# A change to a kernel

A Trainium2 kernel in raw Bass. Each change is traced through the code before it is run; then its result is given, and at the end why.

## The inputs

From the reference program:

~~~python
D_MODEL = 1024
BATCH = 1
SEQ = 256
DEPTH = 1
D_RNN = D_MODEL
RNN_HEADS = 8
RNN_BLOCK = D_RNN // RNN_HEADS
RNN_CONV = 4
RG_C = 8.0
ATT_HEADS = 8
HEAD_DIM = 128
ATT_WIDTH = ATT_HEADS * HEAD_DIM
Q_BLOCK = 128
D_FF = 3 * D_MODEL
FFN_CONV = 3
EPS = 1e-6
IN_SPLITS = (D_RNN, D_RNN, ATT_WIDTH, ATT_WIDTH, ATT_WIDTH, D_MODEL, D_MODEL)
D_IN = sum(IN_SPLITS)
MLA_HEADS = 8
MLA_Q_RANK = 256
MLA_KV_RANK = 128
MLA_NOPE = 64
MLA_ROPE = 32
MLA_V = 64
ROPE_THETA = 10000.0
DSA_HEADS = 8
DSA_KV_HEADS = 2
DSA_HEAD_DIM = 64
IDX_HEADS = 8
IDX_DIM = 32
IDX_TOPK_MAX = 256
N_EXPERTS = 32
TOP_K = 4
D_EXPERT = D_MODEL
SWIGLU_ALPHA = 1.702
SWIGLU_LIMIT = 7.0
NORM_EPS = 1e-6
NEG_INF = -1e30
MOE_BLOCK = 128
MIX_WIDTH = MLA_HEADS * MLA_V + DSA_HEADS * DSA_HEAD_DIM
IN_WIDTH = sum(IN_SPLITS_2)
_drawn_inputs = setup_inputs
def setup_inputs(seed=0):
    out = dict(first_inputs(seed))
    for name, value in second_inputs(seed + 1).items():
        if name != "x":
            out[name + "_2"] = value
    return out
def setup_inputs(seed=0):
    import zlib
    import numpy as np
    out = dict(_drawn_inputs(seed))
    spreads = {}
    factors = {'conv_b': 4.135,
     'rg_ba': 8.0,
     'rg_bx': 8.0,
     'q_norm_g': 5.075,
     'k_norm_g': 5.896,
     'ffn_conv_b': 4.924,
     'b_ada_2': 3.201,
     'g_pre_mix_2': 4.492,
     'g_post_mix_2': 22.261,
     'g_pre_ffn_2': 5.279,
     'g_post_ffn_2': 43.564,
     'g_q_a_2': 8.0,
     'g_kv_a_2': 8.0,
     'b_router_2': 8.0,
     'b_mlp1_2': 37.399,
     'b_mlp2_2': 64.0}
    for name, (base, spread) in spreads.items():
        noise = np.random.default_rng([zlib.crc32(name.encode()), seed]).standard_normal(out[name].shape)
        drawn = base * np.exp(spread * noise) if base else spread * noise
        out[name] = jnp.asarray(drawn.astype(out[name].dtype))
    for name, factor in factors.items():
        out[name] = (out[name] * factor).astype(out[name].dtype)
    return out
~~~

## The kernel

This version passes the check below. Parts that the changes do not touch are left out, as marked.

~~~python
from contextlib import ExitStack
import numpy as np
import concourse.bass as bass
from concourse import mybir
F32 = mybir.dt.float32
BF16 = mybir.dt.bfloat16
I32 = mybir.dt.int32
ALU = mybir.AluOpType
ACT = mybir.ActivationFunctionType
AX = mybir.AxisListType
S = 256
D = 1024
NK = 8
EPS = 1e-6
NEG = -1e30
NE = 32
CAP = 64
RING = 15
SLOT = 2048
COLS = {}
def _layout_cols():
    n = 0
    for name, w in (("c", 8), ("c2", 8), ("ada_b", 48), ("b_ada2", 48), ("norm1", 8), ("norm2", 8),
                    ("conv_w", 32), ("conv_b", 8), ("ba", 8), ("bx", 8), ("lam", 8), ("qg", 1), ("kg", 1),
                    ("fw", 144), ("fb", 48), ("pre_mix", 8), ("post_mix", 8), ("pre_ffn", 8),
                    ("post_ffn", 8), ("gq", 2), ("gkv", 1)):
        COLS[name] = (n, w)
        n += w
    return n
NCOL = _layout_cols()
CONST = {}
def _layout_consts():
    n = 0
    for name, w in (("ident", 128), ("ones", 128), ("nones", 128), ("negU", 128), ("uinc", 128), ("smask", 384),
                    ("sbias", 384), ("cbias", 384), ("iota", 256), ("freq", 1), ("sign", 1)):
        CONST[name] = (n, w)
        n += w
    return n
NCONST = _layout_consts()
def constants():
    c = np.zeros((128, NCONST), np.float32)
    def put(name, v):
        o, w = CONST[name]
        c[:, o:o + w] = v
# ... lines 45 to 60 left out
    fr = np.float32(10000.0) ** (-np.arange(half, dtype=np.float32) / np.float32(half))
# ... lines 62 to 64 left out
def two_pi_parts():
    rest = 2.0 * np.pi
    parts = []
    for _ in range(4):
        e = np.floor(np.log2(rest))
        q = 2.0 ** (e - 11)
        v = np.floor(rest / q) * q
        parts.append(float(v))
        rest -= v
    return parts
class Prog:
    ENGINES = ("pe", "act", "dve", "pool", "sp")
    def __init__(self, me, eng, semaphore):
        self.me, self.eng, self.semaphore = me, eng, semaphore
        self.new_semaphores("")
    def new_semaphores(self, suffix):
        self.sem = {e: self.semaphore("s_" + e + suffix) for e in self.ENGINES}
        self.restart()
    def restart(self):
        self.cnt = {e: 0 for e in self.ENGINES}
        self.seen = {}
    def wait(self, eng, *tokens):
        if eng != self.me:
            return
        for t in _flat(tokens):
            sem, val = (self.sem[t[0]], t[1]) if isinstance(t[0], str) else t
            if self.seen.get(id(sem), 0) < val:
                self.seen[id(sem)] = val
                self.eng.wait_ge(sem, val)
    def op(self, eng, fn, *tokens, inc=True):
        self.wait(eng, *tokens)
        if inc:
            self.cnt[eng] += 1
        if eng == self.me:
            made = fn(self.eng)
            if inc:
                made.then_inc(self.sem[eng], 1)
        return (eng, self.cnt[eng]) if inc else None
    def dma(self, eng, fn, sem, *tokens):
        self.wait(eng, *tokens)
        if eng == self.me:
            fn(self.eng).then_inc(sem, 16)
    def last(self, eng):
        return (eng, self.cnt[eng]) if self.cnt[eng] else None
    def begin_if(self, engines, load, limit):
        self.before, self.saw = dict(self.cnt), dict(self.seen)
        self.branch = ExitStack()
        if self.me in engines:
            self.branch.enter_context(self.eng.If(load(self.eng) > limit))
    def end_if(self, engines):
        self.branch.close()
        self.seen = self.saw
        if self.me in engines:
            with self.eng.Else():
                self.eng.wait_ge(self.sem[self.me], self.before[self.me])
                self.eng.sem_inc(self.sem[self.me], self.cnt[self.me] - self.before[self.me])
    def begin_loop(self, engines, load):
        self.restart()
        self.rounds = ExitStack()
        if self.me in engines:
            self.rounds.enter_context(self.eng.While(lambda: load(self.eng) > 0))
    def end_loop(self, load, clear, bar, go, again):
        if self.me == "sp":
            self.eng.wait_ge(bar, len(go))
            for s in clear:
                self.eng.sem_clear(s)
            self.eng.sem_clear(bar)
            with self.eng.If(load(self.eng) > 0):
                for dst, src, sem in again:
                    self.eng.dma_start(dst, src).then_inc(sem, 16)
            for s in go.values():
                self.eng.sem_inc(s, 1)
        elif self.me in go:
            self.eng.wait_ge(self.sem[self.me], self.cnt[self.me])
            self.eng.sem_inc(bar, 1)
            self.eng.wait_ge(go[self.me], 1)
            self.eng.sem_clear(go[self.me])
        self.rounds.close()
        self.restart()
def _flat(x):
    for t in x:
        if t is None:
            continue
        if isinstance(t, tuple):
            yield t
        else:
            yield from _flat(t)
def program(nc, a, out, stage=99):
    with ExitStack() as ctx:
        made = {}
        def sb(name, shape, dt=F32):
            if name not in made:
                made[name] = ctx.enter_context(nc.sbuf_tensor(name, shape, dt))
            return made[name]
        def psum(name):
            if name not in made:
                made[name] = ctx.enter_context(nc.psum_tensor(name, [128, 512], F32))
            return made[name]
        def sem(name):
            if name not in made:
                made[name] = ctx.enter_context(nc.semaphore(name))
            return made[name]
# ... lines 167 to 173 left out
def walk(me, eng, a, out, sb, psum, sem):
        P = Prog(me, eng, sem)
        serial = [False]
        def V(fn, *w):
            return P.op("dve", fn, P.last("dve") if serial[0] else None, *w)
        def A(fn, *w):
            return P.op("act", fn, *w)
        def G(fn, *w):
            return P.op("pool", fn, *w)
        def T(fn, *w, inc=False):
            return P.op("pe", fn, *w, inc=inc)
        ring = sb("ring", [128, RING, SLOT])
# ... lines 186 to 190 left out
        hT = sb("hT", [128, 8, 256])
        SCN = 14700
        scr = sb("scr", [128, SCN])
        B = [psum(f"bank{i}") for i in range(8)]
        def K(name, a0=0, a1=None):
            o, w = CONST[name]
            return con[:, o + a0:o + (w if a1 is None else a1)]
        def C(name, i=0, n=1):
            o, w = COLS[name]
            return col[:, o + i:o + i + n]
        used = [0]
        def carve(*dims):
            n = int(np.prod(dims))
            o = used[0]
            used[0] += n
            assert used[0] <= SCN, used[0]
            v = scr[:, o:o + n]
            if len(dims) == 2:
                v = v.rearrange("p (a b) -> p a b", a=dims[0])
            if len(dims) == 3:
                v = v.rearrange("p (a b c) -> p a b c", a=dims[0], b=dims[1])
            return v
        def fence():
            every = [P.last(e) for e in ("pe", "act", "dve", "pool")]
            for e in ("pe", "act", "dve", "pool"):
                P.wait(e, *every)
            used[0] = 0
        freed = {i: None for i in range(8)}
        turn = [0]
        pool_banks = [list(range(8))]
        def bank():
            lst = pool_banks[0]
            i = lst[turn[0] % len(lst)]
            turn[0] += 1
            return i, B[i], freed[i]
# ... lines 226 to 229 left out
        def slot_view(s, src, n):
            dst = ring[0:src.shape[0], s, 0:n]
            if len(src.shape) == 3:
                dst = dst.rearrange("p (a b) -> p a b", a=src.shape[1])
            return dst
        def load(src, n=SLOT):
            s = piece[0] % RING
            piece[0] += 1
            assert slot_free[s] is not False
            slot_use[s] += 16
            dst = slot_view(s, src, n)
            P.dma("sp", lambda e: e.dma_start(dst, src), slot_sem[s], slot_free[s])
            slot_free[s] = False
            return s, ring[:, s, 0:n], (slot_sem[s], slot_use[s])
        def done(s, token):
            slot_free[s] = token
        s_small = [sem(f"small{i}") for i in range(8)]
# ... lines 247 to 255 left out
        def rms(src, n, dim, sq, rst, width, *w):
            flat = src.rearrange("p a b -> p (a b)") if n > 1 else src
            sqf = sq.rearrange("p a b -> p (a b)") if n > 1 else sq
            t = A(lambda e: e.activation(sqf, flat, ACT.Square), *w)
            i, b, fr = bank()
            for k in range(n):
                rk = sq[:, k, :] if n > 1 else sq
                tt = T(lambda e, k=k, rk=rk: e.matmul(b[:, 0:width], K("ones"), rk, start=(k == 0), stop=(k == n - 1)),
                       t, fr, t_con, inc=(k == n - 1))
            t = A(lambda e: e.activation(rst, b[:, 0:width], ACT.Sqrt, bias=eps[:, 0:1], scale=1.0 / dim), tt, t_eps)
            freed[i] = t
            return V(lambda e: e.reciprocal(rst, rst), t)
# ... lines 268 to 270 left out
        def make_crep(src, *w):
            v = None
            for k in range(8):
                v = V(lambda e, k=k: e.tensor_scalar(crep[:, k, :], K("ones", 0, 32), src[:, k:k + 1], None, ALU.mult),
                      t_con, t_col, P.last("pe"), *w)
            return v
# ... lines 277 to 315 left out
        def tiles2(v, rhs, w, kn=8, b=None, fr=None):
            for j in range(2):
                for k in range(kn):
                    t = T(lambda e, j=j, k=k: e.matmul(b[:, 256 * j:256 * j + 256],
                                                       v[:, k * 256 + j * 128:k * 256 + j * 128 + 128],
                                                       rhs[:, k, :], start=(k == 0), stop=(k == kn - 1)),
                          fr, w, inc=(j == 1 and k == kn - 1))
            return t
# ... lines 324 to 336 left out
        def w_in(ci):
            s, v, tl = load(a["w_in"][ci])
            return s, v, tl
        def t_tile_chunk(ci):
            s, v, tl = w_in(ci)
            i, b, fr = bank()
            t = tiles2(v, hT, [tl, t_h], b=b, fr=fr)
            done(s, t)
            return i, b, t
# ... lines 346 to 409 left out
        def att2(h):
            i, b, t1 = att[h]
            w0, w1 = Wt[8][:, 0:384], Wt[9][:, 0:384]
            T(lambda e: e.matmul(b[:, 0:384], K("negU"), w1, start=False, stop=False, skip_group_check=True), t1)
            t = T(lambda e: e.matmul(b[:, 128:256], K("nones"), w1[:, 256:384], start=False, stop=True,
                                     skip_group_check=True), inc=True)
            t1 = V(lambda e: e.tensor_tensor(w0, b[:, 0:384], K("sbias"), ALU.add), t, P.last("act"))
            freed[i] = t1
            t1 = A(lambda e: e.activation(w0, w0, ACT.Exp), t1)
            att[h] = t1
        def att3(h):
            w0 = Wt[8][:, 0:384]
            i, b, fr = bank()
            T(lambda e: e.matmul(b[:, 0:256], vv[:, 0, h * 128:(h + 1) * 128], w0[:, 0:256], start=True, stop=False,
                                 skip_group_check=True), fr, att[h], t_v)
            t = T(lambda e: e.matmul(b[:, 128:256], vv[:, 1, h * 128:(h + 1) * 128], w0[:, 256:384], start=False,
                                     stop=True, skip_group_check=True), inc=True)
            t1 = V(lambda e: e.tensor_copy(qk[0][:, h, :], b[:, 0:256]), t)
            freed[i] = t1
            att[h] = t1
        def step(n):
            if n % 2 == 0:
                if n >= 2:
                    att3(n // 2 - 1)
                if n < 16:
                    att1(n // 2)
            else:
                att2(n // 2)
        def mixv(c):
            return mix[:, 2 * c:2 * c + 2, :].rearrange("p a b -> p (a b)")
# ... lines 440 to 527 left out
        t_m2 = ada(a["ada_w"], 2, 0, "ada_b", t_c)
        def project_add(w, src, t_src, blk, gate, scale=None):
            o = []
            for c in range(4):
# ... lines 532 to 541 left out
            return o
        P.wait("dve", t_m1, t_m2)
        t_x1 = project_add(a["w_out"], mix, [t_mix[c] for c in range(4)], 0, 16)
        fence()
# ... lines 546 to 614 left out
        cs = carve(256)
        dist, isc, selb = carve(384), carve(384), carve(384)
        W = [carve(512) for _ in range(6)]
# ... lines 618 to 632 left out
        t1 = V(lambda e: e.tensor_single_scalar(pci[:, 0, :], posc, 12, ALU.arith_shift_right), (s_p[1], 16))
        t1 = V(lambda e: e.tensor_single_scalar(pci[:, 1, :], posc, 4095, ALU.bitwise_and), t1)
        t = V(lambda e: e.tensor_copy(phi, pi[:, 0, :]), t)
        t = V(lambda e: e.tensor_copy(plo, pi[:, 1, :]), t)
        t1 = V(lambda e: e.tensor_copy(pcf[:, :, :], pci[:, :, :]), t1)
        for tt, o0, w in ((0, 0, 128), (1, 128, 256)):
# ... lines 639 to 644 left out
            t_dist = A(lambda e: e.activation(d, d, ACT.Abs), t2)
            P.wait("dve", t_dist)
        ang, r1, r2 = W[2][:, 0:256], W[2][:, 256:512], W[3][:, 0:256]
        r3 = W[3][:, 256:512]
        TP = two_pi_parts()
        t = V(lambda e: e.scalar_tensor_tensor(ang, phi, 4096.0, plo, ALU.mult, ALU.add), t)
        t = V(lambda e: e.tensor_scalar(ang, ang, K("freq"), None, ALU.mult), t, t_con)
        for _ in range(2):
# ... lines 653 to 666 left out
        t1 = V(lambda e: e.memset(halfpi[:, :], np.pi / 2))
        t2 = A(lambda e: e.activation(r1[64:96, :], ang[64:96, :], ACT.Abs), t)
        t2 = A(lambda e: e.activation(cs[64:96, :], r1[64:96, :], ACT.Sin, scale=-1.0, bias=halfpi[64:96, 0:1]),
               t2, t1)
        t3 = A(lambda e: e.activation(cs[96:128, :], ang[96:128, :], ACT.Sin), t)
        t_cs = V(lambda e: e.tensor_scalar(cs[96:128, :], cs[96:128, :], K("sign")[96:128, :], None, ALU.mult), t3)
        t_cs = [t_cs, t2]
        def chunk2(n):
            s, v, tl = load(a["w2in"][n])
            i, b, fr = bank()
            t = tiles2(v, hT, [tl, t_h], b=b, fr=fr)
            done(s, t)
            return i, b, t
        i, b, t = chunk2(4)
        t_qi = A(lambda e: e.activation(qi.rearrange("p a b -> p (a b)"), b[:, :], ACT.Copy), t)
        freed[i] = t_qi
        i, b, t = chunk2(5)
        t1 = A(lambda e: e.activation(ki, b[:, 0:256], ACT.Copy), t)
        t_ki = A(lambda e: e.activation(kd, b[:, 256:512], ACT.Copy), t)
        freed[i] = t_ki
        s, v, tl = load(a["wv"], 8 * 136)
        i, b, fr = bank()
        for tt in range(2):
# ... lines 690 to 697 left out
        freed[i] = t_w
# ... lines 699 to 717 left out
        def topk():
            for lo, hi in ((0, 128), (128, 384)):
                sv = isc[:, lo:hi]
                t = t_is
                for _ in range(8):
                    t = V(lambda e: e.max(m8, sv), t)
                    t = V(lambda e: e.match_replace(sv, m8, sv, -3e38), t)
            t = V(lambda e: e.tensor_scalar(selb, isc, -2e38, NEG, ALU.is_gt, ALU.mult), t)
            return V(lambda e: e.tensor_tensor(selb, selb, K("cbias"), ALU.add), t)
# ... lines 727 to 729 left out
        t1 = V(lambda e: e.tensor_copy(cqf, b[:, :]), t)
        freed[i] = t1
        t2 = rms(cq, 2, 256, W[0].rearrange("p (a b) -> p a b", a=2), W[1][:, 0:256], 256, t1)
# ... lines 733 to 736 left out
        t1 = V(lambda e: e.tensor_copy(ckv, b[:, 0:256]), t)
        t2 = V(lambda e: e.tensor_tensor(W[5][64:96, 0:256], b[64:96, 256:512], cs[64:96, :], ALU.mult), t, t_cs)
        t3 = V(lambda e: e.tensor_tensor(W[5][64:96, 256:512], b[96:128, 256:512], cs[96:128, :], ALU.mult), t)
        freed[i] = t3
        t3 = V(lambda e: e.tensor_tensor(W[5][64:96, 0:256], W[5][64:96, 0:256], W[5][64:96, 256:512], ALU.add),
               t2, t3)
        t_kr = V(lambda e: e.tensor_copy(kh[64:96, :, :],
                                         W[5][64:96, 0:256].unsqueeze(1).to_broadcast([32, 8, 256])), t3)
        t2 = rms(ckv, 1, 128, W[0][:, 0:256], W[1][:, 0:256], 256, t1, t_cq)
# ... lines 746 to 751 left out
        s, v, tl = load(a["qb"])
# ... lines 753 to 773 left out
        s, v, tl = load(a["kvb"], 1024)
# ... lines 775 to 783 left out
        for tt in range(2):
# ... lines 785 to 866 left out
        for c in range(4):
            s, v, tl = load(a["w_o"][c])
            i, b, fr = bank()
            t = tiles2(v, mix2, [tl, t_mx], b=b, fr=fr)
            done(s, t)
            t_mo = V(lambda e: e.tensor_copy(mo[:, 2 * c:2 * c + 2, :].rearrange("p a b -> p (a b)"), b[:, :]), t)
            freed[i] = t_mo
        t_r = rms(mo, 8, D, sq, W[0][:, 0:256], 256, t_mo, P.last("pe"))
        t1 = V(lambda e: e.tensor_tensor(mc[:, 8:16], modc[:, 1, 16:24], C("post_mix", 0, 8), ALU.mult))
        t2 = V(lambda e: e.tensor_tensor(mo, mo, W[0][:, 0:256].unsqueeze(1).to_broadcast([128, 8, 256]), ALU.mult),
# ... lines 877 to 885 left out
        fence()
        h4 = carve(2, 1024)
        acc = carve(2, 1024)
        lg, mk, gt, posm = carve(2, 32), carve(2, 32), carve(2, 32), carve(2, 32)
        tmp = [carve(2, 32) for _ in range(3)]
        sm = carve(32)
        mm8 = carve(2, 8)
        zer = carve(32)
        cntf = carve(32)
        gT = carve(2, 128)
        xe = [carve(512) for _ in range(3)]
        selT = [carve(256) for _ in range(3)]
        sel = [carve(2, 64) for _ in range(2)]
        selg = [carve(2, 128) for _ in range(2)]
        w0, w1, w2, aT, ysb = [carve(512) for _ in range(5)]
        b1h = carve(1024)[0:96].bitcast(BF16)
        sel96 = carve(1024)[0:96].bitcast(BF16)
        cnti = sb("cnti", [128, 33], I32)
        s_wr, v, tl = load(a["wr"], 256)
        i, b, fr = bank()
        for tt in range(2):
            for k in range(8):
                t = T(lambda e: e.matmul(b[:, 32 * tt:32 * tt + 32], hT[:, k, tt * 128:(tt + 1) * 128],
                                         v[:, k * 32:(k + 1) * 32], start=(k == 0), stop=(k == 7)),
                      fr, tl, inc=(tt == 1 and k == 7))
        done(s_wr, t)
        brt = sb("brt", [128, 32])
        P.dma("sp", lambda e: e.dma_start(brt[:, :], a["br"]), s_p[2])
# ... lines 914 to 916 left out
        freed[i] = t_lg
        t_z = V(lambda e: e.memset(zer, 0.0))
        t_g = []
        for tt in range(2):
            l = lg[:, tt, :]
# ... lines 922 to 925 left out
            t1 = V(lambda e: e.tensor_scalar(gtt, l, v4, 0.0, ALU.is_gt, ALU.add, accum_out=so[:, 0:1]), t)
            t2 = V(lambda e: e.tensor_scalar(eq, l, v4, None, ALU.is_equal), t)
            t2 = V(lambda e: e.tensor_tensor_scan(cum, eq, zer, 0.0, ALU.add, ALU.add), t2, t_z)
            t1 = V(lambda e: e.tensor_scalar(so[:, 1:2], so[:, 0:1], -1.0, 4.0, ALU.mult, ALU.add), t1)
# ... lines 930 to 937 left out
        i, b, fr = bank()
# ... lines 939 to 943 left out
        t1 = V(lambda e: e.tensor_tensor(posm, b[:, 0:64].rearrange("p (a b) -> p a b", a=2), mk, ALU.mult), t)
        t2 = V(lambda e: e.tensor_copy(cntf, b[:, 64:96]), t)
        freed[i] = t2
        t_pos = V(lambda e: e.tensor_scalar(posm, posm, -1.0, None, ALU.add), t1)
        t_ci = V(lambda e: e.tensor_copy(cnti[:, 0:32], cntf), t2)
        t_ci = V(lambda e: e.tensor_reduce(cnti[:, 32:33], cntf, AX.X, ALU.max), t2)
        for tt in range(2):
# ... lines 951 to 958 left out
        s_b2, vb2, tl = load(a["b2"], 1024)
        i, b, fr = bank()
        for tt in range(2):
# ... lines 962 to 964 left out
        freed[i] = t
        t_acc = []
        for tt in range(2):
            for q in range(2):
                i, b, fr = bank()
                t1 = T(lambda e: e.matmul(b[:, :], gT[0:32, tt, :], vb2[0:32, q * 512:(q + 1) * 512], start=True,
                                          stop=True), fr, tl, t, inc=True)
                t_acc.append(V(lambda e: e.tensor_copy(acc[:, tt, q * 512:(q + 1) * 512], b[:, :]), t1))
                freed[i] = t_acc[-1]
        done(s_b2, t1)
        s_b1, vb1, tl = load(a["b1"], 2048)
        t = tl
        for q in range(4):
            src = vb1[0:96, q * 512:(q + 1) * 512]
            fb, ff_ = w0[0:96, :], w1[0:96, :]
            hb16 = w2[0:96, 0:256].bitcast(BF16)
            dst = b1h[:, q * 512:(q + 1) * 512]
            t = V(lambda e: e.tensor_copy(hb16, src), t)
            t = V(lambda e: e.tensor_copy(dst[0:32], hb16[0:32]), t)
# ... lines 984 to 989 left out
            t = V(lambda e: e.tensor_copy(dst[64:96], ff_[64:96]), t)
        t_b1 = t
        done(s_b1, t)
        s_s, vs, tl = load(a["sel96"])
        t_s96 = V(lambda e: e.tensor_copy(sel96, vs[0:96, :]), tl)
        done(s_s, t_s96)
        fence_tokens = [P.last(e) for e in ("pe", "act", "dve")]
        for e_ in ("pe", "act", "dve"):
            P.wait(e_, fence_tokens, [freed[n] for n in range(8)])
        P.wait("sp", t_ci)
        for e_ in ("pe", "act", "dve"):
            P.wait(e_, t_ci, t_b1, t_s96, t_pos, t_g)
        serial[0] = False
        pool_banks[0] = [2, 3]
        hid = [B[0], B[1]]
        OUT = [[B[4], B[5]], [B[6], B[7]]]
        xe_free, selT_free, sel_free = [None] * 3, [None] * 3, [None] * 2
        hid_free, act_free, aT_free, y_free, w_free = [[None] for _ in range(5)]
        gathered = {}
        def gather(x, c):
            buf = 2 if c else x % 2
            i2 = c
            io = K("iota", 128 * c, 128 * c + 128)
            for tt in range(2):
                t1 = V(lambda e: e.tensor_scalar(sel[i2][:, tt, :], io[:, 0:64], posm[:, tt, x:x + 1], None,
                                                 ALU.is_equal), sel_free[i2], t_pos)
                t2 = V(lambda e: e.tensor_scalar(selg[i2][:, tt, :], io, posm[:, tt, x:x + 1], gt[:, tt, x:x + 1],
                                                 ALU.is_equal, ALU.mult), sel_free[i2], t_g)
            i, b, fr = bank()
            for k in range(8):
                for tt in range(2):
                    t = T(lambda e: e.matmul(b[:, 64 * k:64 * k + 64], h4[:, tt, k * 128:(k + 1) * 128],
                                             sel[i2][:, tt, :], start=(tt == 0), stop=(tt == 1)), fr, t1, t_h4,
                          inc=(k == 7 and tt == 1))
            t1 = A(lambda e: e.activation(xe[buf], b[:, :], ACT.Copy), t, xe_free[buf])
            freed[i] = t1
            i, b, fr = bank()
            for tt in range(2):
                t = T(lambda e: e.transpose(b[:, 128 * tt:128 * tt + 128], selg[i2][:, tt, :], K("ident")), fr, t2,
                      inc=(tt == 1))
            sel_free[i2] = t
            t2 = A(lambda e: e.activation(selT[buf], b[:, 0:256], ACT.Copy), t, selT_free[buf])
            freed[i] = t2
            gathered[x, c] = (t1, t2)
        def up(x, c, pieces_):
            buf = 2 if c else x % 2
            for n in range(2):
                for hf in range(2):
                    o0 = hf * 1024 + n * 512
                    T(lambda e: e.matmul(hid[n][64 * hf:64 * hf + 64, :], sel96[:, x * 64:(x + 1) * 64],
                                         b1h[:, o0:o0 + 512], start=True, stop=False, skip_group_check=True),
                      hid_free[0], t_b1, t_s96)
            for k in range(8):
                s, v, tl = pieces_[k]
                for n in range(2):
                    for hf in range(2):
                        o0 = hf * 1024 + n * 512
                        t = T(lambda e: e.matmul(hid[n][64 * hf:64 * hf + 64, :], xe[buf][:, k * 64:(k + 1) * 64],
                                                 v[:, o0:o0 + 512], start=False, stop=(k == 7),
                                                 skip_group_check=True),
                              tl, gathered[x, c][0], inc=(k == 7 and n == 1 and hf == 1))
            xe_free[buf] = t
            ts = []
            for n in range(2):
                hv = hid[n][:, :].rearrange("p (f two) -> p f two", two=2)
                sl = slice(256 * n, 256 * n + 256)
                tg = V(lambda e: e.tensor_scalar(w0[:, sl], hv[:, :, 0], 7.0, None, ALU.min), t, act_free[0])
                tl2 = V(lambda e: e.tensor_scalar(w1[:, sl], hv[:, :, 1], -7.0, 7.0, ALU.max, ALU.min), t)
                hid_free[0] = tl2
                tsg = A(lambda e: e.activation(w2[:, sl], w0[:, sl], ACT.Sigmoid, scale=1.702), tg, w_free[0])
                t3 = V(lambda e: e.scalar_tensor_tensor(w1[:, sl], w1[:, sl], 1.0, w0[:, sl], ALU.add, ALU.mult),
                       tg, tl2)
                ts.append(V(lambda e: e.tensor_tensor(w0[:, sl], w1[:, sl], w2[:, sl], ALU.mult), t3, tsg))
            w_free[0] = ts[-1]
            return ts
        first = [True]
        def down(x, c, ts, pieces_):
            buf = 2 if c else x % 2
            i, b, fr = bank()
            for q in range(4):
                t = T(lambda e: e.transpose(b[:, 128 * q:128 * q + 128], w0[:, 128 * q:128 * q + 128], K("ident")),
                      fr, ts[q // 2], inc=(q == 3))
            act_free[0] = t
            t = A(lambda e: e.activation(aT, b[:, :], ACT.Copy), t, aT_free[0])
            freed[i] = t
            i, b, fr = bank()
            for kt in range(8):
                s, v, tl = pieces_[kt // 2]
                q, hf = kt % 4, kt // 4
                for oh in range(2):
                    t1 = T(lambda e: e.matmul(b[64 * oh:64 * oh + 64, :],
                                              aT[:, 128 * q + 64 * hf:128 * q + 64 * hf + 64],
                                              v[:, (kt % 2) * 1024 + oh * 512:(kt % 2) * 1024 + oh * 512 + 512],
                                              start=(kt == 0), stop=(kt == 7), skip_group_check=True), fr, t, tl,
                           inc=(kt == 7 and oh == 1))
            aT_free[0] = t1
            t1 = A(lambda e: e.activation(ysb, b[:, :], ACT.Copy), t1, y_free[0])
            freed[i] = t1
            new = first[0]
            for tt in range(2):
                for oh in range(2):
                    t = T(lambda e: e.matmul(OUT[tt][oh][:, :], selT[buf][64 * oh:64 * oh + 64,
                                                                         tt * 128:(tt + 1) * 128],
                                             ysb[64 * oh:64 * oh + 64, :], start=new, stop=False,
                                             skip_group_check=True), t1, gathered[x, c][1],
                          inc=(tt == 1 and oh == 1))
            y_free[0] = t
            selT_free[buf] = t
            first[0] = False
        w1_v = a["w_mlp1"].rearrange("x (k p) n -> x k p n", p=128)
        w2_v = a["w_mlp2"].rearrange("x (m k p) n -> x m p k n", p=128, k=2)
        plan = []
        for x in range(NE):
            plan += [(w1_v[x, k], 1) for k in range(8)] + [(w2_v[x, m], 2) for m in range(4)]
        phase_sems = [sem(f"wl{n}") for n in range(RING)]
        slot_sem[:] = phase_sems
        slot_use[:] = [0] * RING
        again = []
        ahead = []
        for src, _ in plan[:RING]:
            s = piece[0] % RING
            ahead.append(load(src))
            again.append((slot_view(s, src, SLOT), src, phase_sems[s]))
        P.new_semaphores("_l")
        engines = ("pe", "act", "dve", "sp")
        def rest(e):
            return e.value_load(cnti[0:1, 32:33], min_val=-1000, max_val=256)
        P.begin_loop(engines, rest)
        t_pos = t_g = t_h4 = t_b1 = None
        t_s96 = []
        for n in range(8):
            freed[n] = None
        nload = [RING]
        def next_pieces(n):
            o = []
            while len(queue) < n:
                queue.append(load(plan[nload[0]][0]))
                nload[0] += 1
            for _ in range(n):
                o.append(queue.pop(0))
            return o
        queue = list(ahead)
        for s, _, _ in ahead:
            slot_free[s] = False
        gather(0, 0)
        for x in range(NE):
            p1 = next_pieces(8)
            p2 = next_pieces(4)
            ts = up(x, 0, p1)
            if x + 1 < NE:
                gather(x + 1, 0)
            down(x, 0, ts, p2)
            P.begin_if(("pe", "act", "dve"), lambda e: e.value_load(cnti[0:1, x:x + 1], min_val=-1000, max_val=256),
                       CAP)
            gather(x, 1)
            ts = up(x, 1, p1)
            down(x, 1, ts, p2)
            P.end_if(("pe", "act", "dve"))
            for s, _, _ in p1 + p2:
                done(s, P.last("pe"))
        serial[0] = True
        for tt in range(2):
            for q in range(2):
                V(lambda e: e.tensor_tensor(acc[:, tt, q * 512:(q + 1) * 512], OUT[tt][q][:, :],
                                            acc[:, tt, q * 512:(q + 1) * 512], ALU.add), P.last("pe"))
        P.wait("dve", P.last("act"), P.last("pe"))
        V(lambda e: e.tensor_scalar(posm, posm, -2.0 * CAP, None, ALU.add))
        V(lambda e: e.tensor_scalar(cntf, cntf, -2.0 * CAP, None, ALU.add))
        V(lambda e: e.tensor_copy(cnti[:, 0:32], cntf))
        V(lambda e: e.tensor_reduce(cnti[:, 32:33], cntf, AX.X, ALU.max))
        clear = [P.sem[e] for e in ("pe", "act", "dve")] + phase_sems
        go = {e: sem("go_" + e) for e in ("pe", "act", "dve")}
        P.end_loop(rest, clear, sem("bar"), go, again)
        ss = sm
        t_f = []
        for tt in range(2):
            t = A(lambda e: e.activation(h4[:, tt, :], acc[:, tt, :], ACT.Square, accum_out=ss[:, tt:tt + 1]))
            t = A(lambda e: e.activation(ss[:, 2 + tt:3 + tt], ss[:, tt:tt + 1], ACT.Sqrt, bias=eps[:, 0:1],
                                         scale=1.0 / D), t)
            t = V(lambda e: e.reciprocal(ss[:, 4 + tt:5 + tt], ss[:, 2 + tt:3 + tt]), t)
            t_f.append(V(lambda e: e.tensor_scalar(acc[:, tt, :], acc[:, tt, :], ss[:, 4 + tt:5 + tt], None,
                                                   ALU.mult), t))
        pool_banks[0] = list(range(8))
        for n in (4, 5, 6, 7):
            freed[n] = t_f
        for n in (0, 1, 2, 3):
            freed[n] = None
        t_c1 = V(lambda e: e.tensor_tensor(mc[:, 0:8], modc[:, 1, 40:48], C("post_ffn", 0, 8), ALU.mult))
        s_out = sem("s_out")
        for c in range(4):
            i, b, fr = bank()
# ... lines 1181 to 1192 left out
    def np_(n):
        return np.asarray(i[n])
    def cols(n):
        return np_(n).reshape(-1, 128).T
    def pieces(w, width=256):
        k, n = w.shape
        return np.ascontiguousarray(w.reshape(k // 128, 128, n // width, width).transpose(2, 1, 0, 3)).reshape(
            n // width, 128, k // 128 * width)
# ... lines 1201 to 1213 left out
    up = np_("ffn_up")[0].reshape(8, 128, 2, 24, 128)
# ... lines 1215 to 1242 left out
def kernel(**inputs):
# ... lines 1244 to 1247 left out
    for name, v in lay_out(inputs).items():
        arrays["in_" + name] = v
        aps[name] = nc.dram_tensor("in_" + name, v.shape, mybir.dt.from_np(v.dtype), kind="ExternalInput").ap()
    o = nc.dram_tensor("out_xT", (128, 8, 256), F32, kind="ExternalOutput").ap()
# ... lines 1252 to 1256 left out
~~~

## The check

Each version is built for the chip and then run in the instruction-level simulator with its race detector on. The run must end, and the outputs must be finite and agree with the reference within bounds. A version can fail by a data race, a semaphore race, a deadlock, NaN or inf, wrong values, a read of memory that it has not written, or a refusal by the build. The simulator fills memory that was never written with NaN and refuses most reads of bytes that still belong to an earlier tile. The race detector takes semaphore waits and drains, with what follows from them, as order. Queue order serves between TensorE's matmuls and transposes, except in the row-tile case below; on another engine it does not order a compute instruction's write after an earlier compute instruction's read, whatever the distance. It also counts as data races, when nothing orders them, two engines on one PSUM bank and 32-partition quadrant, reads included; two matmuls from different row tiles of one tiling mode into one bank and quadrant; and two Pool instructions in which different Q7 cores both read or both write the same 16 partitions, the cores being counted from each operand's start partition. A wait on an engine's compute instruction covers its earlier compute instructions. Most reads of SBUF or PSUM bytes last written under another tensor's name are refused, padding included.

## Change 1, to the kernel above

~~~diff
--- before.py
+++ after.py
@@ -106,18 +106,27 @@
             fn(self.eng).then_inc(sem, 16)
     def last(self, eng):
         return (eng, self.cnt[eng]) if self.cnt[eng] else None
-    def begin_if(self, engines, load, limit):
-        self.before, self.saw = dict(self.cnt), dict(self.seen)
+    def begin_if(self, engines, taken):
+        self.engines, self.before, self.saw = engines, dict(self.cnt), dict(self.seen)
         self.branch = ExitStack()
         if self.me in engines:
-            self.branch.enter_context(self.eng.If(load(self.eng) > limit))
-    def end_if(self, engines):
+            self.branch.enter_context(self.eng.If(taken))
+        self.full = None
+    def begin_else(self):
         self.branch.close()
-        self.seen = self.saw
-        if self.me in engines:
-            with self.eng.Else():
-                self.eng.wait_ge(self.sem[self.me], self.before[self.me])
-                self.eng.sem_inc(self.sem[self.me], self.cnt[self.me] - self.before[self.me])
+        self.full = self.cnt
+        self.cnt, self.seen = dict(self.before), dict(self.saw)
+        self.branch = ExitStack()
+        if self.me in self.engines:
+            self.branch.enter_context(self.eng.Else())
+    def end_if(self):
+        if self.full is None:
+            self.begin_else()
+        if self.me in self.engines and self.full[self.me] > self.cnt[self.me]:
+            self.eng.wait_ge(self.sem[self.me], self.cnt[self.me])
+            self.eng.sem_inc(self.sem[self.me], self.full[self.me] - self.cnt[self.me])
+        self.branch.close()
+        self.cnt, self.seen = self.full, self.saw
     def begin_loop(self, engines, load):
         self.restart()
         self.rounds = ExitStack()
@@ -893,11 +902,13 @@
         zer = carve(32)
         cntf = carve(32)
         gT = carve(2, 128)
-        xe = [carve(512) for _ in range(3)]
-        selT = [carve(256) for _ in range(3)]
+        xe = [[carve(512), carve(512)] for _ in range(2)]
+        selT = [[carve(256), carve(256)] for _ in range(2)]
+        xg = carve(512)
         sel = [carve(2, 64) for _ in range(2)]
         selg = [carve(2, 128) for _ in range(2)]
-        w0, w1, w2, aT, ysb = [carve(512) for _ in range(5)]
+        w0, w1, w2 = [carve(512) for _ in range(3)]
+        actb = [w0, carve(512)]
         b1h = carve(1024)[0:96].bitcast(BF16)
         sel96 = carve(1024)[0:96].bitcast(BF16)
         cnti = sb("cnti", [128, 33], I32)
@@ -1000,102 +1011,116 @@
         for e_ in ("pe", "act", "dve"):
             P.wait(e_, t_ci, t_b1, t_s96, t_pos, t_g)
         serial[0] = False
-        pool_banks[0] = [2, 3]
-        hid = [B[0], B[1]]
+        HID = [[B[0], B[1]], [B[2], B[3]]]
         OUT = [[B[4], B[5]], [B[6], B[7]]]
-        xe_free, selT_free, sel_free = [None] * 3, [None] * 3, [None] * 2
-        hid_free, act_free, aT_free, y_free, w_free = [[None] for _ in range(5)]
-        gathered = {}
+        spare = hT[:, :, :].rearrange("p a b -> p (a b)")
+        aT = [spare[:, 0:512], spare[:, 512:1024]]
+        ysb = [spare[:, 1024:1536], spare[:, 1536:2048]]
+        tok = {}
         def gather(x, c):
-            buf = 2 if c else x % 2
-            i2 = c
             io = K("iota", 128 * c, 128 * c + 128)
+            xb, sb_ = xe[c][x % 2], selT[c][x % 2]
             for tt in range(2):
-                t1 = V(lambda e: e.tensor_scalar(sel[i2][:, tt, :], io[:, 0:64], posm[:, tt, x:x + 1], None,
-                                                 ALU.is_equal), sel_free[i2], t_pos)
-                t2 = V(lambda e: e.tensor_scalar(selg[i2][:, tt, :], io, posm[:, tt, x:x + 1], gt[:, tt, x:x + 1],
-                                                 ALU.is_equal, ALU.mult), sel_free[i2], t_g)
-            i, b, fr = bank()
-            for k in range(8):
-                for tt in range(2):
-                    t = T(lambda e: e.matmul(b[:, 64 * k:64 * k + 64], h4[:, tt, k * 128:(k + 1) * 128],
-                                             sel[i2][:, tt, :], start=(tt == 0), stop=(tt == 1)), fr, t1, t_h4,
-                          inc=(k == 7 and tt == 1))
-            t1 = A(lambda e: e.activation(xe[buf], b[:, :], ACT.Copy), t, xe_free[buf])
-            freed[i] = t1
-            i, b, fr = bank()
+                t_s = V(lambda e: e.tensor_scalar(sel[c][:, tt, :], io[:, 0:64], posm[:, tt, x:x + 1], None,
+                                                  ALU.is_equal), tok.get(("sel", c)))
             for tt in range(2):
-                t = T(lambda e: e.transpose(b[:, 128 * tt:128 * tt + 128], selg[i2][:, tt, :], K("ident")), fr, t2,
-                      inc=(tt == 1))
-            sel_free[i2] = t
-            t2 = A(lambda e: e.activation(selT[buf], b[:, 0:256], ACT.Copy), t, selT_free[buf])
-            freed[i] = t2
-            gathered[x, c] = (t1, t2)
-        def up(x, c, pieces_):
-            buf = 2 if c else x % 2
-            for n in range(2):
+                t_sg = V(lambda e: e.tensor_scalar(selg[c][:, tt, :], io, posm[:, tt, x:x + 1],
+                                                   gt[:, tt, x:x + 1], ALU.is_equal, ALU.mult), tok.get(("selg", c)))
+            for tt in range(2):
                 for hf in range(2):
-                    o0 = hf * 1024 + n * 512
-                    T(lambda e: e.matmul(hid[n][64 * hf:64 * hf + 64, :], sel96[:, x * 64:(x + 1) * 64],
-                                         b1h[:, o0:o0 + 512], start=True, stop=False, skip_group_check=True),
-                      hid_free[0], t_b1, t_s96)
-            for k in range(8):
-                s, v, tl = pieces_[k]
+                    t = T(lambda e: e.matmul(B[3][64 * hf:64 * hf + 64, :], sel[c][:, tt, :],
+                                             h4[:, tt, hf * 512:(hf + 1) * 512], start=(tt == 0), stop=(tt == 1),
+                                             skip_group_check=True), t_s, freed[3], inc=(tt == 1 and hf == 1))
+            tok["sel", c] = t
+            t_xg = A(lambda e: e.activation(xg, B[3][:, :], ACT.Copy), t, tok.get("xg"))
+            for tt in range(2):
+                t = T(lambda e: e.transpose(B[2][:, 128 * tt:128 * tt + 128], selg[c][:, tt, :], K("ident")), t_sg,
+                      freed[2], inc=(tt == 1))
+            tok["selg", c] = t
+            t_sT = V(lambda e: e.tensor_copy(sb_, B[2][:, 0:256]), t, tok.get(("selT", c, x % 2)))
+            freed[2] = t_sT
+            for q in range(4):
+                t = T(lambda e: e.transpose(B[3][:, 128 * q:128 * q + 128], xg[:, 128 * q:128 * q + 128],
+                                            K("ident")), t_xg, inc=(q == 3))
+            tok["xg"] = t
+            t_xe = A(lambda e: e.activation(xb, B[3][:, :], ACT.Copy), t, tok.get(("xe", c, x % 2)))
+            freed[3] = t_xe
+            tok["gathered", c, x] = (t_xe, t_sT)
+        def up(x, cs, pieces_):
+            for c in cs:
                 for n in range(2):
                     for hf in range(2):
                         o0 = hf * 1024 + n * 512
-                        t = T(lambda e: e.matmul(hid[n][64 * hf:64 * hf + 64, :], xe[buf][:, k * 64:(k + 1) * 64],
-                                                 v[:, o0:o0 + 512], start=False, stop=(k == 7),
-                                                 skip_group_check=True),
-                              tl, gathered[x, c][0], inc=(k == 7 and n == 1 and hf == 1))
-            xe_free[buf] = t
+                        T(lambda e: e.matmul(HID[c][n][64 * hf:64 * hf + 64, :], sel96[:, x * 64:(x + 1) * 64],
+                                             b1h[:, o0:o0 + 512], start=True, stop=False, skip_group_check=True),
+                          [freed[0], freed[1]] if c == 0 else [freed[2], freed[3]])
+            o = []
+            for k in range(8):
+                s, v, tl = pieces_[k]
+                xo = 128 * (k % 4) + 64 * (k // 4)
+                for c in cs:
+                    for n in range(2):
+                        for hf in range(2):
+                            o0 = hf * 1024 + n * 512
+                            t = T(lambda e: e.matmul(HID[c][n][64 * hf:64 * hf + 64, :],
+                                                     xe[c][x % 2][:, xo:xo + 64], v[:, o0:o0 + 512], start=False,
+                                                     stop=(k == 7), skip_group_check=True),
+                                  tl, tok["gathered", c, x][0], inc=(c == cs[-1] and n == 1 and hf == 1))
+                o.append(t)
+            return o
+        def act(c, t):
             ts = []
             for n in range(2):
-                hv = hid[n][:, :].rearrange("p (f two) -> p f two", two=2)
+                hv = HID[c][n][:, :].rearrange("p (f two) -> p f two", two=2)
                 sl = slice(256 * n, 256 * n + 256)
-                tg = V(lambda e: e.tensor_scalar(w0[:, sl], hv[:, :, 0], 7.0, None, ALU.min), t, act_free[0])
+                tg = V(lambda e: e.tensor_scalar(actb[c][:, sl], hv[:, :, 0], 7.0, None, ALU.min), t,
+                       tok.get(("actb", c)), tok.get("w"))
                 tl2 = V(lambda e: e.tensor_scalar(w1[:, sl], hv[:, :, 1], -7.0, 7.0, ALU.max, ALU.min), t)
-                hid_free[0] = tl2
-                tsg = A(lambda e: e.activation(w2[:, sl], w0[:, sl], ACT.Sigmoid, scale=1.702), tg, w_free[0])
-                t3 = V(lambda e: e.scalar_tensor_tensor(w1[:, sl], w1[:, sl], 1.0, w0[:, sl], ALU.add, ALU.mult),
-                       tg, tl2)
-                ts.append(V(lambda e: e.tensor_tensor(w0[:, sl], w1[:, sl], w2[:, sl], ALU.mult), t3, tsg))
-            w_free[0] = ts[-1]
-            return ts
-        first = [True]
-        def down(x, c, ts, pieces_):
-            buf = 2 if c else x % 2
-            i, b, fr = bank()
+                tsg = A(lambda e: e.activation(w2[:, sl], actb[c][:, sl], ACT.Sigmoid, scale=1.702), tg, tok.get("w"))
+                t3 = V(lambda e: e.scalar_tensor_tensor(w1[:, sl], w1[:, sl], 1.0, actb[c][:, sl], ALU.add,
+                                                        ALU.mult), tg, tl2)
+                freed[2 * c + n] = tl2
+                ts.append((sl, t3, tsg))
+            o = [V(lambda e: e.tensor_tensor(actb[c][:, sl], w1[:, sl], w2[:, sl], ALU.mult), t3, tsg)
+                 for sl, t3, tsg in ts]
+            tok["w"] = o
+            return o
+        def turn_act(c, ts):
             for q in range(4):
-                t = T(lambda e: e.transpose(b[:, 128 * q:128 * q + 128], w0[:, 128 * q:128 * q + 128], K("ident")),
-                      fr, ts[q // 2], inc=(q == 3))
-            act_free[0] = t
-            t = A(lambda e: e.activation(aT, b[:, :], ACT.Copy), t, aT_free[0])
-            freed[i] = t
-            i, b, fr = bank()
+                t = T(lambda e: e.transpose(B[2 + c][:, 128 * q:128 * q + 128], actb[c][:, 128 * q:128 * q + 128],
+                                            K("ident")), freed[2 + c], ts[q // 2], inc=(q == 3))
+            tok["actb", c] = t
+            t = A(lambda e: e.activation(aT[c], B[2 + c][:, :], ACT.Copy), t, tok.get(("aT", c)))
+            freed[2 + c] = t
+            return t
+        def down(x, cs, ta, pieces_, new):
+            o = []
             for kt in range(8):
                 s, v, tl = pieces_[kt // 2]
                 q, hf = kt % 4, kt // 4
-                for oh in range(2):
-                    t1 = T(lambda e: e.matmul(b[64 * oh:64 * oh + 64, :],
-                                              aT[:, 128 * q + 64 * hf:128 * q + 64 * hf + 64],
-                                              v[:, (kt % 2) * 1024 + oh * 512:(kt % 2) * 1024 + oh * 512 + 512],
-                                              start=(kt == 0), stop=(kt == 7), skip_group_check=True), fr, t, tl,
-                           inc=(kt == 7 and oh == 1))
-            aT_free[0] = t1
-            t1 = A(lambda e: e.activation(ysb, b[:, :], ACT.Copy), t1, y_free[0])
-            freed[i] = t1
-            new = first[0]
-            for tt in range(2):
-                for oh in range(2):
-                    t = T(lambda e: e.matmul(OUT[tt][oh][:, :], selT[buf][64 * oh:64 * oh + 64,
-                                                                         tt * 128:(tt + 1) * 128],
-                                             ysb[64 * oh:64 * oh + 64, :], start=new, stop=False,
-                                             skip_group_check=True), t1, gathered[x, c][1],
-                          inc=(tt == 1 and oh == 1))
-            y_free[0] = t
-            selT_free[buf] = t
-            first[0] = False
+                for c in cs:
+                    for oh in range(2):
+                        t = T(lambda e: e.matmul(B[2 + c][64 * oh:64 * oh + 64, :],
+                                                 aT[c][:, 128 * q + 64 * hf:128 * q + 64 * hf + 64],
+                                                 v[:, (kt % 2) * 1024 + oh * 512:(kt % 2) * 1024 + oh * 512 + 512],
+                                                 start=(kt == 0), stop=(kt == 7), skip_group_check=True), ta[c], tl,
+                              inc=(kt % 2 == 1 and c == cs[-1] and oh == 1))
+                if kt % 2:
+                    o.append(t)
+            for c in cs:
+                tok["aT", c] = t
+                ty = A(lambda e: e.activation(ysb[c], B[2 + c][:, :], ACT.Copy), o[-1], tok.get(("y", c)))
+                freed[2 + c] = ty
+                for tt in range(2):
+                    for oh in range(2):
+                        t = T(lambda e: e.matmul(OUT[tt][oh][:, :],
+                                                 selT[c][x % 2][64 * oh:64 * oh + 64, tt * 128:(tt + 1) * 128],
+                                                 ysb[c][64 * oh:64 * oh + 64, :], start=(new and c == 0), stop=False,
+                                                 skip_group_check=True), ty, tok["gathered", c, x][1],
+                              inc=(tt == 1 and oh == 1))
+                tok["y", c] = t
+                tok["selT", c, x % 2] = t
+            return o
         w1_v = a["w_mlp1"].rearrange("x (k p) n -> x k p n", p=128)
         w2_v = a["w_mlp2"].rearrange("x (m k p) n -> x m p k n", p=128, k=2)
         plan = []
@@ -1115,8 +1140,6 @@
         def rest(e):
             return e.value_load(cnti[0:1, 32:33], min_val=-1000, max_val=256)
         P.begin_loop(engines, rest)
-        t_pos = t_g = t_h4 = t_b1 = None
-        t_s96 = []
         for n in range(8):
             freed[n] = None
         nload = [RING]
@@ -1131,22 +1154,54 @@
         queue = list(ahead)
         for s, _, _ in ahead:
             slot_free[s] = False
-        gather(0, 0)
+        many = {}
+        def lists(x):
+            gather(x, 0)
+            n = {}
+            for me_ in ("pe", "act", "dve"):
+                if P.me == me_:
+                    n[me_] = P.eng.value_load(cnti[0:1, x:x + 1], min_val=-1000, max_val=256) > CAP
+            many[x] = n.get(P.me)
+            P.begin_if(("pe", "act", "dve"), many[x])
+            gather(x, 1)
+            P.end_if()
+        lists(0)
         for x in range(NE):
+            if x + 1 < NE:
+                lists(x + 1)
             p1 = next_pieces(8)
+            P.begin_if(("pe",), many[x])
+            tk = up(x, (0, 1), p1)
+            P.begin_else()
+            up(x, (0,), p1)
+            P.end_if()
+            for (s, _, _), t in zip(p1, tk):
+                done(s, t)
+            tok["xe", 0, x % 2] = tok["xe", 1, x % 2] = tk[-1]
+            ta = {}
+            ts = act(0, tk[-1])
+            P.begin_if(("act", "dve", "pe"), many[x])
+            t1_ = act(1, tk[-1])
+            ta[1] = turn_act(1, t1_)
+            P.end_if()
+            freed[2] = [freed[2], P.last("dve")]
+            ta[0] = turn_act(0, ts)
             p2 = next_pieces(4)
-            ts = up(x, 0, p1)
-            if x + 1 < NE:
-                gather(x + 1, 0)
-            down(x, 0, ts, p2)
-            P.begin_if(("pe", "act", "dve"), lambda e: e.value_load(cnti[0:1, x:x + 1], min_val=-1000, max_val=256),
-                       CAP)
-            gather(x, 1)
-            ts = up(x, 1, p1)
-            down(x, 1, ts, p2)
-            P.end_if(("pe", "act", "dve"))
-            for s, _, _ in p1 + p2:
-                done(s, P.last("pe"))
+            kept = dict(freed), dict(tok)
+            P.begin_if(("pe", "act"), many[x])
+            td = down(x, (0, 1), ta, p2, x == 0)
+            P.begin_else()
+            freed.update(kept[0])
+            tok.clear()
+            tok.update(kept[1])
+            down(x, (0,), ta, p2, x == 0)
+            P.end_if()
+            for (s, _, _), t in zip(p2, td):
+                done(s, t)
+            for n in (2, 3):
+                freed[n] = P.last("act")
+            for c in (0, 1):
+                tok["y", c] = tok["selT", c, x % 2] = tok["aT", c] = P.last("pe")
         serial[0] = True
         for tt in range(2):
             for q in range(2):
~~~

### Trace

1. The hunks, in order.
- `Prog`: `begin_if` takes a ready condition `taken`; `begin_else` is new; `end_if` pads the Else path only by `full - cnt`.
- Carves: `xe` and `selT` become two sets of two, `xg` is new, `actb = [w0, carve(512)]`, and `aT`, `ysb` leave `scr`.
- MoE body: `HID` takes banks 0-3, `aT`/`ysb` live in `hT`, tokens move to `tok`. `gather` goes through `xg` and transposes in B[2], B[3]; `up` and `down` take both halves; `act` and `turn_act` are split out.
- The `None` resets of old tokens go.
- The expert loop: `lists(x)`, three more Ifs per expert, `done` per piece, `kept` state.

2. `Prog`. `begin_else` closes the If, keeps `full`, and restores `cnt` from `before` and `seen` from `saw`. Nothing is emitted between the If's close and `self.eng.Else()`. With no explicit Else, `end_if` calls `begin_else` itself and pads from `before` to `full`, as the old code did. An engine pads only after `wait_ge(self.sem[self.me], self.cnt[self.me])`, so its real work is finished first. Does any branch use an engine outside its list? `gather` uses dve, pe, act (listed); `up` only pe; `act`/`turn_act` use all three; `down` pe and act. None escapes.

3. Counts of the two paths. `up` increments once per k in both (`c == cs[-1]`): 8 and 8, so no padding, and `tk[k]` means the same count either way. `down`, both halves: 4 for odd kt plus one per c, 6 on pe and 2 on act; single half: 5 and 1. Padding is 1 each. `td` holds before+1 to before+4 in both paths. A token of an untaken branch is met only by padding after the engine's earlier work, so waits on it remain sufficient.

4. Condition. `n[me_] = P.eng.value_load(...) > CAP` stands outside any If, before `begin_if`, once per engine and expert; it is used in four Ifs. `many[x]` is None for sp, which is in no list. cnti changes only at the round's end, after `P.wait("dve", P.last("act"), P.last("pe"))`. Whether 32 values kept in `many` hold registers is builder behaviour that the lines do not show; at most two are live at once in the program.

5. Space: 4912 up to `gT`; xe 2048, selT 1024, xg 512, sel 256, selg 512, w0-w2 1536, the second actb 512, b1h and sel96 2048. Total 13360 of 14700 columns. No new SBUF.

6. Is `hT` free? Its printed readers are PE matmuls; ACT writes `aT` and `ysb` after `P.wait(e_, fence_tokens, ...)` with `P.last("pe")`. The later epilogue is partly left out, and no printed line after the loop reads hT. The tensor name stays the same, and the slices 0:512 to 1536:2048 fill 8*256 exactly, each written whole before its read.

7. Gather layout. B[3] row 64*hf+slot, column d holds feature 512*hf+d. Transpose block q puts feature 512*hf+128q+p at partition p, column 128q+64*hf+slot. For k=5: hf=1, q=1, and `xo = 128 * (k % 4) + 64 * (k // 4)` is 192, which matches. The two hf groups start in different quadrants, so one start does not clear the other. All 128 rows are written, so xg holds no NaN.

8. Banks 2 and 3 in x=0. gather(0,0): B[3] matmuls, ACT reads t_xg, PE transposes into B[3] wait t_xg, ACT reads t_xe, `freed[3]`. B[2]: transposes, DVE reads, `freed[2] = t_sT`. gather(0,1) and then gather(1,0) wait on both. up c=1 waits `[freed[2], freed[3]]`. act(1) reads by DVE and sets both to tl2. turn_act(1) writes B[3] after it. turn_act(0) writes B[2] after `[freed[2], P.last("dve")]`, which covers the tl2 read, or the t_sT read when untaken. down's matmuls wait `ta[c]`, the copy that emptied the same bank. Is B[3] safe when untaken? PE leaves it alone until the next gather, whose `freed[3] = P.last("act")` covers t_xe. Closed.

9. Banks 0 and 1: up(x+1) waits freed[0] and freed[1], the tl2 of each n; tg precedes tl2 on DVE and is covered. ACT never reads HID. Banks 4-7: start is set once per bank, at x==0, c==0, in both paths; oh=0 and oh=1 row tiles write different banks, as `OUT[tt][oh]` says.

10. Row tiles in B[2], B[3]: sel96 has K=96 from partition 0, all others K=128; no two row tiles at different positions write there. The pair sel96/xe is what banks 0-1 already carried.

11. WAR on buffers. actb[c]: tg waits the PE transposes `tok["actb"]` and `tok["w"]`. w1: tl2 follows tg on DVE, after tg's wait on `tok["w"]`, so earlier reads by the final multiplies are finished. w2: ACT waits `tok["w"]`, in act(1) the multiplies of act(0). Final multiply waits t3 and tsg, the two readers of actb. The n slices are disjoint. Closed.

12. sel and selg wait their PE readers; xg waits `tok["xg"]`, the transposes of the earlier gather, c=0 to c=1 included. xe of parity (x+1)%2 waits tk[-1] of x-1; selT of that parity waits `P.last("pe")` after down(x-1). aT and ysb also wait `P.last("pe")`. The Else's `tok.clear(); tok.update(kept[1])` keeps `("gathered", 0, x)`, which it reads.

13. Does a skipped wait leak from a branch? `seen` is restored to `saw` after both bodies, so waits done only inside are repeated outside.

14. Ring. x=0 takes pieces 0-11 of 15 ahead. x=1: p1 needs 12-19, loading 15-19 into slots of pieces 0-4, done. p2 loads 20-23 over 5-8, done. x=2 p1 loads 24-31 over 9-16, all of x<=1. In general p1 reaches back to at most 12x-8 and p2 to 12x-4, both earlier experts; for x=31 the same. The assert holds, sp waits only on earlier PE work. PE waits each `tl` in both paths before the matmul whose token frees the slot, so the next DMA increment is ordered after that wait.

15. Cycle check: DVE act(0), If act(1); ACT sigmoids, If (sigmoids, aT[1]), aT[0]; PE up, If turn_act(1), turn_act(0). The orders agree across engines. lists(x+1) waits only on down(x-1). No cycle.

16. Legality: the DVE copy takes one PSUM input to SBUF; ACT writes SBUF; every matmul output is 512 fp32 columns or fewer. Removed `t_pos`, `t_h4` waits were already None in the loop; the waits before it remain. `freed` is reset, and `tok` is empty on trip 0; the round's end joins all engines through `bar`, so a second round is ordered.

17. Nothing failed. The riskiest new access is turn_act(0)'s write of B[2], which has two possible previous readers; `freed[2] = [freed[2], P.last("dve")]` closes it. What remains is the builder's handling of a stored condition and of registers, and an unseen late reader of hT. The forecast is a pass.

Verdict before the run: it passes the check (chance of passing: 83 in 100).

### Result

The version passed the check.

## Why change 1 passed

A near version deadlocked:

~~~text
DeadlockException: Deadlock detected!
simulate(): machine quiescent with 23 timeline(s) still parked — deadlock:
  Core 0: ACT waits for PE, PE waits for ACT.
  The program has branches, so an instruction said to be still to come may never run.
  Core 0: ACT is stuck at I-12558 (Activation, kernel.py:1112): s_pe_l (Sem151) is 26 and must be >= 27. PE I-3253 (Matmult, kernel.py:1031) adds 1 on each pass of its loop, and PE is stuck in that loop at I-3555; 1219 more instructions would add to it.
[cut]
~~~

From that version to this one:

~~~diff
--- before.py
+++ after.py
@@ -1188,7 +1188,11 @@
             ta[0] = turn_act(0, ts)
             p2 = next_pieces(4)
+            kept = dict(freed), dict(tok)
             P.begin_if(("pe", "act"), many[x])
             td = down(x, (0, 1), ta, p2, x == 0)
             P.begin_else()
+            freed.update(kept[0])
+            tok.clear()
+            tok.update(kept[1])
             down(x, (0,), ta, p2, x == 0)
             P.end_if()
~~~

The easiest place to break was the Else copy of `down`. Both bodies are traced one after the other: `begin_else` restores `cnt` and `seen`, but `freed` and `tok` belong to the kernel and keep what the If body wrote. There `tok["y", c] = t` stores PE count before+5 for c=0, the `OUT` matmuls.

In the single-half path the `ysb[0]` copy waits on `o[-1]` (before+4) and on `tok.get(("y", c))`. With the stale token it would wait for before+5, which is the `OUT` matmul that itself waits on `ty`, this copy. `tok.clear()` and `tok.update(kept[1])` put back the earlier token; `freed.update(kept[0])` does the same for the banks.

The near version lacks these lines, and its message fits at x=0. PE increments are 12 from four gathers, 8 from `up` and 2 from `turn_act`, so before is 22. The four of `down` make 26, and ACT needs 27. I-12558 is likely that copy, and PE at I-3555 likely the `OUT` matmul. The rule comes from the code: a branch may wait only on counts that its own path reaches without the waiting instruction or anything that waits on it.

On a chip. No chip run of this version is shown, and a pass in the simulator leaves that open.

The trace in hindsight. The pass was reached, but the decisive restore was only brushed. Step 12 credits it with keeping `("gathered", 0, x)`, which `down` never overwrites; the entry that matters is `("y", 0)`. Step 15 found no cycle without testing that wait.

Step 3 is false in "A token of an untaken branch is met only by padding": when the two-half `down` is skipped, real instructions supply before+1 to before+5 on PE and before+1 on ACT, and padding adds only one on each. Its counts 6/2 and 5/1 recount correctly, as do the 13360 columns and the ring ranges.

Step 4's doubt about stored conditions and registers, and step 6's about an unseen reader of `hT`, rested on unprinted behaviour or lines; the result settles both for this check.

To carry over. When a builder traces an If body and an Else body in turn with semaphore counts, check that every table of tokens the first body writes, not only the counters, is restored before the second body reads it.
